# A change to a kernel

A Trainium2 kernel in raw Bass. Each change is traced through the code before it is run; then its result is given, and at the end why.

## The inputs

From the reference program:

~~~python
D_MODEL = 2048
BATCH = 1
SEQ = 256
DEPTH = 2
CHUNK = 64
N_A_LAYERS = DEPTH // 2
N_B_LAYERS = DEPTH - N_A_LAYERS
EPS = 1e-6
DA_HEAD_DIM = 64
DA_V_DIM = 2 * DA_HEAD_DIM
DA_HEADS = D_MODEL // DA_V_DIM
DA_Q_BLOCK = 128
SW_HEAD_DIM = 64
SW_HEADS = D_MODEL // SW_HEAD_DIM
SW_KV_HEADS = SW_HEADS // 8
SW_GROUP = SW_HEADS // SW_KV_HEADS
WINDOW = 128
WINDOW_CHUNKS = WINDOW // CHUNK
BAND = WINDOW_CHUNKS * CHUNK
REL_BUCKETS = 32
REL_MAX_DIST = 128
REL_HEADS = 2 * DA_HEADS
PEER_HEADS = 8
PEER_NKEYS = 128
PEER_EXPERTS = PEER_NKEYS * PEER_NKEYS
PEER_QDIM = 256
PEER_HALF = PEER_QDIM // 2
PEER_TOPK = 16
PEER_TOKEN_BLOCK = 128
kernel_name = 'yoco_diffattn_swa_sinks_peer_trunk'
_drawn_inputs = setup_inputs
def setup_inputs(seed: int = 0):
    key = jax.random.key(seed)
    ks = jax.random.split(key, 24)
    f32 = jnp.float32
    def nrm(k, shape, scale):
        return jax.random.normal(k, shape, f32) * scale
    def gain(k, shape):
        return 1.0 + 0.01 * jax.random.normal(k, shape, f32)
    qkv_out = 4 * DA_HEADS * DA_HEAD_DIM + DA_HEADS * DA_V_DIM
    return {
        'x': nrm(ks[0], (BATCH, SEQ, D_MODEL), 1.0),
        'rel_bias': nrm(ks[1], (REL_BUCKETS, REL_HEADS), 0.5),
        'a_norm': gain(ks[2], (N_A_LAYERS, D_MODEL)),
        'a_w_qkv': nrm(ks[3], (N_A_LAYERS, D_MODEL, qkv_out), D_MODEL ** -0.5),
        'a_q_norm': gain(ks[4], (N_A_LAYERS, DA_HEAD_DIM)),
        'a_k_norm': gain(ks[5], (N_A_LAYERS, DA_HEAD_DIM)),
        'a_lambda': nrm(ks[6], (N_A_LAYERS, 4, DA_HEAD_DIM), 0.1),
        'a_subln': gain(ks[7], (N_A_LAYERS, DA_V_DIM)),
        'a_w_o': nrm(ks[8], (N_A_LAYERS, DA_HEADS * DA_V_DIM, D_MODEL), (DA_HEADS * DA_V_DIM) ** -0.5),
        'kv_norm': gain(ks[9], (D_MODEL,)),
        'kv_w': nrm(ks[10], (D_MODEL, 2 * SW_KV_HEADS * SW_HEAD_DIM), D_MODEL ** -0.5),
        'kv_k_norm': gain(ks[11], (SW_HEAD_DIM,)),
        'b_norm': gain(ks[12], (N_B_LAYERS, D_MODEL)),
        'b_w_q': nrm(ks[13], (N_B_LAYERS, D_MODEL, SW_HEADS * SW_HEAD_DIM), D_MODEL ** -0.5),
        'b_q_norm': gain(ks[14], (N_B_LAYERS, SW_HEAD_DIM)),
        'b_sinks': nrm(ks[15], (N_B_LAYERS, SW_HEADS), 0.5),
        'b_w_o': nrm(ks[16], (N_B_LAYERS, SW_HEADS * SW_HEAD_DIM, D_MODEL), (SW_HEADS * SW_HEAD_DIM) ** -0.5),
        'ffn_norm': gain(ks[17], (DEPTH, D_MODEL)),
        'peer_w_query': nrm(ks[18], (DEPTH, D_MODEL, PEER_HEADS * PEER_QDIM), D_MODEL ** -0.5),
        'peer_sub_keys': nrm(ks[19], (DEPTH, 2, PEER_NKEYS, PEER_HALF), PEER_HALF ** -0.5),
        'peer_u': nrm(ks[20], (DEPTH, PEER_EXPERTS, D_MODEL), D_MODEL ** -0.5),
        'peer_v': nrm(ks[21], (DEPTH, PEER_EXPERTS, D_MODEL), PEER_HEADS ** -0.5),
    }
def setup_inputs(seed=0):
    import zlib
    import numpy as np
    out = dict(_drawn_inputs(seed))
    spreads = {}
    factors = {'a_q_norm': 2.972,
     'a_k_norm': 2.923,
     'a_subln': 2.757,
     'kv_norm': 7.234,
     'kv_k_norm': 8.0,
     'b_norm': 8.0,
     'b_q_norm': 8.0,
     'b_sinks': 8.0}
    for name, (base, spread) in spreads.items():
        noise = np.random.default_rng([zlib.crc32(name.encode()), seed]).standard_normal(out[name].shape)
        drawn = base * np.exp(spread * noise) if base else spread * noise
        out[name] = __import__('jax').numpy.asarray(drawn.astype(out[name].dtype))
    for name, factor in factors.items():
        out[name] = (out[name] * factor).astype(out[name].dtype)
    return out
~~~

## The kernel

This version passes the check below. Parts that the changes do not touch are left out, as marked.

~~~python
import math
from contextlib import ExitStack
import numpy as np
import concourse.bass as bass
from concourse import mybir
F32 = mybir.dt.float32
F32R = mybir.dt.float32r
U32 = mybir.dt.uint32
ALU = mybir.AluOpType
ACT = mybir.ActivationFunctionType
AX = mybir.AxisListType
P = 128
D = 2048
T = 256
TT = T // P
KC = D // P
QKV = 3 * D
NB = 512
# ... lines 19 to 24 left out
HD = 64
KVH = 4
GROUP = MAPS // KVH
CHUNK = 64
BUCKETS = 32
MAX_DIST = 128
RELS = 2 * T - 1
NKEYS = 128
PH = 8
TOPK = 16
EPS = 1e-6
LAM_INIT = 0.8 - 0.6 * math.exp(0.0)
LOWEST = -3.0e38
# ... lines 38 to 43 stand in the diff
for _name, _n, _k in PHASES:
    UNIT0[_name], GROUP0[_name] = _u, _g
    _u += _n * _k
    _g += 0 if _name[0] == "v" else _n
GROUPS = {name: n for name, n, _ in PHASES}
UNITS = {name: n * k for name, n, k in PHASES}
def build(nc, d):
    ctx = ExitStack()
    with ctx:
        def sb(name, shape, dt=F32, c=ctx):
            return c.enter_context(nc.sbuf_tensor(name, shape, dt))
        def sem(name):
            return ctx.enter_context(nc.semaphore(name))
# ... lines 57 to 59 left out
        ident = sb("ident", [P, P])
        iota = sb("iota", [P, P])
# ... lines 62 to 66 left out
        ones = sb("ones", [P, 1])
# ... lines 68 to 77 left out
        pmask = sb("pmask", [P, 3 * P])
        with ExitStack() as c:
            s_sb = sb("s_sb", [P, 3, NB], c=c)
# ... lines 81 to 99 stand in the diff
        sb("hT_pad", [P, KC * 2 * T])
        with ExitStack() as c:
            h = sb("h", [P, TT, D], c=c)
            xn = sb("xn", [P, TT, D], c=c)
            with ExitStack() as c2:
                qkv = sb("qkv", [P, TT, QKV], c=c2)
                bias = sb("bias", [P, MAPS, 3 * P], c=c2)
            with ExitStack() as c2:
# ... lines 108 to 119 left out
                eq = sb("eq", [P, PH * TOPK // 2, TOPK], c=c2)
        with ExitStack() as c:
            act = sb("act", [P, NKEYS, T], c=c)
        ps = ctx.enter_context(nc.psum_tensor("ps", [P, 8, NB], F32))
        landed = [sem(f"landed{k}") for k in range(SLOTS)]
        hi_done = sem("hi_done")
        lo_done = sem("lo_done")
        consumed = sem("consumed")
        evac = sem("evac")
        consts = sem("consts")
        brow_done, brow_stored, toep, mask_in, bias_ready = map(sem, ("brow_done", "brow_stored", "toep", "mask_in", "bias_ready"))
        rel_done, subk_in = sem("rel_done"), sem("subk_in")
        lamp, lame, setup = sem("lamp"), sem("lame"), sem("setup")
        sq_ready, sq_used = sem("sq_ready"), sem("sq_used")
        ms_ready, root_ready, xn_ready = sem("ms_ready"), sem("root_ready"), sem("xn_ready")
        turned, ht_hi, ht_lo = sem("turned"), sem("ht_hi"), sem("ht_lo")
        qk_turned, qk_act, qk_dve, zeroed = sem("qk_turned"), sem("qk_act"), sem("qk_dve"), sem("zeroed")
        scored, s_min, p_ready, a_ready, p_turned, pt_ready, pv_done, o_done = map(
# ... lines 138 to 145 stand in the diff
        stored = sem("stored")
        N_CONST = 21
        def groups(eng, name, body):
            n = GROUPS[name]
            if n <= 4:
                for g in range(n):
                    body(g, g)
                return
# ... lines 154 to 159 stand in the diff
            src = d[name]
            def load(n, k, wait):
                if wait:
                    sp.wait_ge(lo_done, n * 2 + 2 * (UNIT0[name] - SLOTS + 1))
                sp.dma_start(raw[:, k, :], src[n]).then_inc(landed[k], 16)
            for k in range(SLOTS):
                load(k, k, UNIT0[name] > 0)
            with sp.Fori(1, UNITS[name] // SLOTS) as i:
# ... lines 168 to 171 left out
        def split_hi(a, name, half, x):
            h0, k, y = 2 * UNIT0[name], x // 2, x % 2
            if y == 0:
                a.wait_ge(landed[k], (half - x) * (16 // (2 * SLOTS)) + (h0 * 16 // (2 * SLOTS) + 16))
            if not is_first(name, half):
                a.wait_ge(consumed, half + (h0 - SPLITS + 1))
            nc.scalar.activation(whi[:, x % SPLITS, :], raw[:, k, y * HALF:(y + 1) * HALF], ACT.Copy).then_inc(hi_done, 1)
        def split_lo(v, name, half, x):
            h0, k, y = 2 * UNIT0[name], x // 2, x % 2
            v.wait_ge(hi_done, half + (h0 + 1))
            if not is_first(name, half):
                v.wait_ge(consumed, half + (h0 - SPLITS + 1))
            nc.vector.tensor_tensor(wlo[:, x % SPLITS, :], raw[:, k, y * HALF:(y + 1) * HALF],
                                    whi[:, x % SPLITS, :].bitcast(F32), ALU.subtract).then_inc(lo_done, 1)
        def start_hi(a, name):
            for x in range(SPLITS):
                split_hi(a, name, x, x)
        def start_lo(v, name):
            for x in range(SPLITS):
                split_lo(v, name, x, x)
        def started(g, x):
            return isinstance(g, int) and g == 0 and x < SPLITS
        def slot_of(name, k):
            return (GROUP0[name] + k) % 2
        def project_pe(pe, name, n_turned):
            def body(g, k):
                if not (name == "qkv" and isinstance(g, int) and g < 2):
                    pe.wait_ge(evac, g + (GROUP0[name] - 1))
                slot = slot_of(name, k)
                for c in range(KC):
                    if isinstance(g, int) and g == 0:
                        pe.wait_ge(ht_lo, KC * (n_turned - 1) + c + 1)
                    pe.wait_ge(lo_done, g * KC + (2 * UNIT0[name] + c + 1))
                    w_hi, w_lo = whi[:, c % SPLITS, :], wlo[:, c % SPLITS, :]
                    for tt in range(TT):
                        out = ps[:, 2 * slot + tt, :]
                        x_hi, x_lo = hT[:, c, 0, tt * P:(tt + 1) * P], hT[:, c, 1, tt * P:(tt + 1) * P]
                        nc.tensor.matmul(out, x_hi, w_hi, start=(c == 0), stop=False)
                        nc.tensor.matmul(out, x_hi, w_lo, start=False, stop=False)
                        last = nc.tensor.matmul(out, x_lo, w_hi, start=False, stop=(c == KC - 1))
                    last.then_inc(consumed, 1)
            groups(pe, name, body)
        def project_act(a, name):
            def body(g, k):
                for x in range(KC):
                    if not started(g, x):
                        split_hi(a, name, g * KC + x, x % (2 * SLOTS))
            groups(a, name, body)
        def project_dve(v, name, take_out):
            def take(g, k):
                v.wait_ge(consumed, g * KC + (2 * UNIT0[name] + KC))
                for tt in range(TT):
                    last = take_out(g, tt, ps[:, 2 * slot_of(name, k) + tt, :])
                last.then_inc(evac, 1)
            def body(g, k):
                for x in range(KC):
                    if x == SPLITS and not (isinstance(g, int) and g == 0):
                        take(g - 1, k - 1)
                    if not started(g, x):
                        split_lo(v, name, g * KC + x, x % (2 * SLOTS))
            groups(v, name, body)
# ... lines 233 to 239 stand in the diff
                for x in range(GH):
                    if isinstance(g, int) and g == 0:
                        pe.wait_ge(ht_lo, KC * (n_turned - 1) + QUART * (x + 1))
                    pe.wait_ge(lo_done, g * GH + (2 * UNIT0[name] + x + 1))
                    for y in range(QUART):
                        c = QUART * x + y
                        nc.tensor.matmul(ps[:, bank, :], whi[:, x, y * P:(y + 1) * P],
                                         hT[:, c, :, :].rearrange("p s t -> p (s t)"), start=(c == 0), stop=False)
# ... lines 248 to 284 stand in the diff
            root_act(a, r, 1)
        def root_act(a, r, width):
            a.wait_ge(ms_ready, r + 1)
            nc.scalar.activation(gss[:, :, 0:width], gss[:, :, 0:width], ACT.Sqrt).then_inc(root_ready, 1)
        def roots_dve(v, link, r, width, n):
            nc.vector.tensor_scalar(gss[:, :, 0:width], gss[:, :, 0:width], 1.0 / n, EPS, ALU.mult,
                                    ALU.add).then_inc(ms_ready, 1)
            v.wait_ge(root_ready, r + 1)
            link(nc.vector.reciprocal(grs[:, :, 0:width], gss[:, :, 0:width]))
        def rows_norm_dve(v, link, r):
            v.wait_ge(sq_ready, 2 * (r + 1))
            roots_dve(v, link, r, 1, D)
            for tt in range(TT):
                last = nc.vector.tensor_scalar(xn[:, tt, :], h[:, tt, :], grs[:, tt, 0:1], None, ALU.mult)
            last.then_inc(xn_ready, 1)
# ... lines 300 to 304 left out
        def heads_norm_dve(v, link, r, src, squares, n_heads, width, write):
            for tt in range(TT):
                v.wait_ge(sq_ready, 2 * r + tt + 1)
                last = nc.vector.tensor_reduce(gss[:, tt, 0:n_heads], squares.rearrange("p (g e) -> p g e", e=width),
                                               AX.X, ALU.add)
                last.then_inc(sq_used, 1)
            v.wait_ge(sq_used, 2 * (1 + [1, 2, 5, 6].index(r)))
            roots_dve(v, link, r, n_heads, width)
            for tt in range(TT):
                last = write(tt, grs[:, tt, 0:n_heads].unsqueeze(2).to_broadcast([P, n_heads, width]))
            last.then_inc(xn_ready, 1)
        def turn_pe(pe, s, n_xn):
            pe.wait_ge(xn_ready, n_xn)
            for c in range(KC):
                if c >= 4 or s > 0:
                    pe.wait_ge(ht_lo, KC * s + max(c - 3, 0))
                for tt in range(TT):
                    last = nc.tensor.transpose(ps[:, 4 + c % 4, tt * P:(tt + 1) * P], xn[:, tt, c * P:(c + 1) * P], ident[:, :])
                last.then_inc(turned, 1)
        def turn_act(a, s, gain):
            for c in range(KC):
                a.wait_ge(turned, KC * s + c + 1)
                nc.scalar.activation(hT[:, c, 0, :], ps[:, 4 + c % 4, 0:T], ACT.Copy, scale=gain(c)).then_inc(ht_hi, 1)
# ... lines 328 to 358 left out
        def turn_qk_pe(pe, layer, n_xn):
            pe.wait_ge(xn_ready, n_xn)
            for n in range(HEADS + KB[layer]):
# ... lines 362 to 368 left out
                for tt in range(TT):
                    last = nc.tensor.transpose(ps[:, 4 + n % 4, tt * P:(tt + 1) * P], qkv[:, tt, col:col + P], ident[:, :])
                last.then_inc(qk_turned, 1)
        def turn_qk_copy(eng, layer, on_act):
# ... lines 373 to 380 left out
            for b in range(KB[layer]):
                eng.wait_ge(qk_turned, base + HEADS + b + 1)
                src, to = ps[:, 4 + b % 4, 0:T], keys_at(b)
# ... lines 384 to 387 left out
        TILES = [(hp, qt) for hp in range(HEADS) for qt in range(TT)]
# ... lines 389 to 392 left out
        def attend_pe(pe, layer):
            n0 = len(TILES) * layer
# ... lines 395 to 406 left out
            def turn(n):
# ... lines 408 to 414 left out
                for m in range(layer + 1):
                    for kt in range(qt + 1):
                        b = (layer + 1) * kt + m
                        last = nc.tensor.transpose(ps[:, 3 + n % 2, b * P:(b + 1) * P],
                                                   s_sb[:, n % 3, m * T + kt * P:m * T + (kt + 1) * P], ident[:, :])
                last.then_inc(p_turned, 1)
            def weigh(n):
# ... lines 422 to 427 left out
                for m in range(layer + 1):
                    for kt in range(qt + 1):
                        b = (layer + 1) * kt + m
                        last = nc.tensor.matmul(ps[:, 5 + n % 2, m * P:m * P + width],
# ... lines 432 to 441 left out
        def attend_act(a, layer):
            n0 = len(TILES) * layer
            def probs(n):
# ... lines 445 to 447 left out
                for m in range(2):
# ... lines 449 to 452 left out
                    last = nc.scalar.activation(s, s, ACT.Exp, bias=nmx[:, n % 3, m:m + 1], scale=-1.0,
# ... lines 454 to 467 left out
        def attend_dve(v, layer, link):
            n0 = len(TILES) * layer
            v.wait_ge(bias_ready, layer + 1)
            def least(n):
# ... lines 472 to 477 left out
                for m in range(2):
                    start = -LOWEST if layer == 0 else nsink[:, 2 * hp + m:2 * hp + m + 1]
                    last = nc.vector.tensor_tensor_reduce(
# ... lines 481 to 484 left out
            def combine(n):
# ... lines 486 to 494 left out
                s0, s1 = s_sb[:, par, 0:keys], s_sb[:, par, T:T + keys]
                link(nc.vector.tensor_scalar(s1, s1, rden[:, par, 1:2], nlam[:, 0:1], ALU.mult, ALU.mult))
                nc.vector.scalar_tensor_tensor(out=s0, in0=s0, scalar=rden[:, par, 0:1], in1=s1,
                                               op0=ALU.mult, op1=ALU.add).then_inc(a_ready, 1)
            def out(n):
                hp, qt = TILES[n]
                v.wait_ge(pv_done, n0 + n + 1)
                o = ps[:, 5 + n % 2, :]
                if layer == 0:
                    last = nc.vector.tensor_copy(xn[:, qt, hp * P:(hp + 1) * P], o[:, 0:P])
                else:
                    for m in range(2):
                        last = nc.vector.tensor_scalar(xn[:, qt, (2 * hp + m) * HD:(2 * hp + m + 1) * HD],
                                                       o[:, m * P:m * P + HD], rden[:, n % 3, m:m + 1], None, ALU.mult)
                last.then_inc(o_done, 1)
# ... lines 510 to 516 left out
        def sub_scores_pe(pe, layer):
            pe.wait_ge(evac, GROUP0[f"pq{layer}"] + KC)
            pe.wait_ge(subk_in, 16 * (layer + 1))
            for q in range(8):
# ... lines 521 to 523 left out
                for x in range(4):
                    last = nc.tensor.matmul(ps[:, 4 + q % 4, x * P:(x + 1) * P], pqT[:, hp0 + x, tt * P:(tt + 1) * P],
                                            subk[:, (hp0 + x) % 2, :], start=True, stop=True)
                last.then_inc(psc_done, 1)
        def sub_scores_act(a, layer):
            for q in range(8):
                tt, hp0 = q // 4, 4 * (q % 4)
                a.wait_ge(psc_done, 8 * layer + q + 1)
                nc.scalar.copy(sc[:, tt, hp0:hp0 + 4, :].rearrange("p a b -> p (a b)"), ps[:, 4 + q % 4, :]).then_inc(sc_copied, 1)
# ... lines 533 to 540 stand in the diff
            elif x == 1:
                nc.vector.max_index(idx[:, 0:8], vals[:, 0:8], src)
                mark(nc.vector.match_replace(spare, vals[:, 0:8], src, LOWEST))
            elif x == 2:
                mark(nc.vector.max(vals[:, 8:16], spare))
            else:
                mark(nc.vector.max_index(idx[:, 8:16], vals[:, 8:16], spare))
        def select_part(v, layer, mark, marked, g, x):
            v.wait_ge(dve_step, marked())
# ... lines 550 to 570 left out
            if g == 0:
                jflat = jf[:, :, :, :].rearrange("p t h k -> p t (h k)")
                if x == 0:
                    nc.vector.tensor_scalar(ja[:, 0, :, :], jflat, 4, None, ALU.logical_shift_right)
                    mark(nc.vector.tensor_scalar(ja[:, 1, :, :], jflat, TOPK - 1, None, ALU.bitwise_and))
                elif x == 1:
                    mark(nc.vector.tensor_copy(itf[:, :, :, :], it[:, :, :, :]))
                elif x == 2:
# ... lines 579 to 589 stand in the diff
                top = itf[:, tt, :, :].rearrange("p (h two) a -> p h two a", two=2)[:, h4, half, :]
                if step == 0:
                    mark(nc.vector.tensor_tensor(eq[:, :, :], iota[:, 0:TOPK].unsqueeze(1).to_broadcast([P, n, TOPK]),
                                                 jaf[:, half, tt, hh * n:(hh + 1) * n].unsqueeze(2).to_broadcast([P, n, TOPK]),
                                                 ALU.is_equal))
# ... lines 595 to 674 stand in the diff
                    a.wait_ge(consumed, j * GH + (2 * UNIT0[name] - GH))
                nc.scalar.activation(ahi[:, k, :], act[:, j, :], ACT.Copy).then_inc(ahi_ready, 1)
# ... lines 677 to 683 stand in the diff
            def body(j, k):
                v.wait_ge(ahi_ready, j + (n0 + 1))
                if not (isinstance(j, int) and j < 2):
                    v.wait_ge(consumed, j * GH + (2 * UNIT0[name] - GH))
                nc.vector.tensor_tensor(alo[:, k, :], act[:, j, :], ahi[:, k, :].bitcast(F32), ALU.subtract).then_inc(alo_ready, 1)
                for x in range(GH):
                    if not started(j, x):
                        split_lo(v, name, j * GH + x, GH * k + x)
            groups(v, name, body)
            v.wait_ge(consumed, 2 * (UNIT0[name] + UNITS[name]))
            v.wait_ge(h_loaded, 16 * (layer + 1))
            for tt in range(TT):
                for c in range(4):
                    last = nc.vector.tensor_tensor(h[:, tt, c * NB:(c + 1) * NB], h_back[:, tt, c * NB:(c + 1) * NB],
                                                   ps[:, 4 * tt + c, :], ALU.add)
            last.then_inc(h_ready, 1)
        def experts_out_pe(pe, layer):
            name = f"v{layer}"
            n0 = NKEYS * layer
            def body(j, k, first=False, end=False):
                pe.wait_ge(alo_ready, j + (n0 + 1))
                for x in range(GH):
                    pe.wait_ge(lo_done, j * GH + (2 * UNIT0[name] + x + 1))
                    for tt in range(TT):
                        out = ps[:, 4 * tt + x, :]
                        a_hi, a_lo = ahi[:, k, tt * P:(tt + 1) * P], alo[:, k, tt * P:(tt + 1) * P]
                        nc.tensor.matmul(out, a_hi, whi[:, x, :], start=first, stop=False, skip_group_check=True)
                        nc.tensor.matmul(out, a_hi, wlo[:, x, :], start=False, stop=False, skip_group_check=True)
                        last = nc.tensor.matmul(out, a_lo, whi[:, x, :], start=False, stop=end, skip_group_check=True)
                    last.then_inc(consumed, 1)
# ... lines 714 to 731 left out
        def _(g):
            g.dma_start(h[:, :, :], d["x"].rearrange("b (t p) n -> p (b t) n", p=P)).then_inc(consts, 16)
            g.dma_start(ident[:, :], d["ident"]).then_inc(consts, 16)
            g.dma_start(iota[:, :], d["iota"]).then_inc(consts, 16)
# ... lines 736 to 744 left out
            g.dma_start(sink[:, :], d["sinks"].to_broadcast([P, MAPS])).then_inc(consts, 16)
            g.dma_start(qkv[:, 1, 0:4 * HD], d["lam"].to_broadcast([P, 4 * HD])).then_inc(consts, 16)
            g.dma_start(qkv[0:BUCKETS, 1, NB:NB + RELS], d["buckets"]).then_inc(consts, 16)
            g.dma_start(qkv[0:BUCKETS, 1, 2 * NB:2 * NB + MAPS], d["rel"]).then_inc(consts, 16)
            nc.gpsimd.memset(ones[:, :], 1.0)
            g.wait_ge(brow_done, 1)
            g.dma_start(d["brow"], qkv[0:MAPS, 0, 0:RELS].unsqueeze(1).to_broadcast([MAPS, P, RELS])).then_inc(brow_stored, 16)
            g.wait_ge(brow_stored, 16)
            def load_bias(layer):
# ... lines 754 to 760 left out
                nc.gpsimd.tensor_tensor(bias[:, :, :], bias[:, :, :], pmask[:, :].unsqueeze(1).to_broadcast([P, MAPS, 3 * P]),
                                        ALU.add).then_inc(bias_ready, 1)
            def peer_side(layer):
                g.dma_start(subk[:, :, :], d["subk"][layer]).then_inc(subk_in, 16)
# ... lines 765 to 770 stand in the diff
            zero_keys_pool(g, 0)
            peer_side(0)
            g.wait_ge(h_ready, 1)
# ... lines 774 to 781 left out
        def _(a):
            a.wait_ge(consts, 16 * N_CONST)
            a.wait_ge(lamp, 1)
            nc.scalar.activation(lam2[:, :], lam2[:, :], ACT.Exp).then_inc(lame, 1)
# ... lines 786 to 789 left out
            a.wait_ge(evac, GROUP0["o0"])
# ... lines 791 to 800 left out
            a.wait_ge(evac, GROUP0["pq0"])
            rows_norm_act(a, 3)
            start_hi(a, "pq0")
            turn_act(a, 2, gain_of(1))
            columns_act(a, "pq0")
# ... lines 806 to 812 stand in the diff
            start_hi(a, "kv")
            turn_act(a, 3, gain_of(2))
            project_act(a, "kv")
# ... lines 816 to 818 left out
            a.wait_ge(evac, GROUP0["o1"])
# ... lines 820 to 826 left out
            turn_act(a, 5, lambda c: ones[:, 0:1])
            project_act(a, "o1")
            a.wait_ge(evac, GROUP0["pq1"])
            rows_norm_act(a, 7)
            start_hi(a, "pq1")
            turn_act(a, 6, gain_of(4))
            columns_act(a, "pq1")
# ... lines 834 to 840 stand in the diff
            steps = [0]
            def mark(ins):
                steps[0] += 1
                ins.then_inc(dve_step, 1)
            def marked():
                return steps[0]
            def link(ins):
                mark(ins)
                v.wait_ge(dve_step, marked())
# ... lines 850 to 854 left out
            def into_h(g, tt, src):
                to = h[:, tt, g * NB:(g + 1) * NB]
                return nc.vector.tensor_tensor(to, to, src, ALU.add)
            def into_pqT(g, k, both):
                nc.vector.tensor_reduce(pqT[:, g, :], both, AX.X, ALU.add).then_inc(evac, 1)
# ... lines 860 to 862 left out
            nc.vector.tensor_reduce(lam2[:, :], lam[:, :, 0, :], AX.X, ALU.add).then_inc(lamp, 1)
# ... lines 864 to 867 left out
            nc.vector.tensor_scalar(nsink[:, :], sink[:, :], -1.0, None, ALU.mult).then_inc(setup, 1)
# ... lines 869 to 872 left out
            nc.vector.tensor_copy(qkv[0:MAPS, 0, 0:RELS], ps[0:MAPS, 7, 0:RELS]).then_inc(brow_done, 1)
# ... lines 874 to 887 left out
            heads_norm_dve(v, link, 2, o_part, qkv[:, 0, 0:D], HEADS, P, in_place(o_part, HEADS, P))
# ... lines 889 to 891 left out
            rows_norm_dve(v, link, 3)
            start_lo(v, "pq0")
            turn_dve(v, 2, gain_of(1))
# ... lines 895 to 903 stand in the diff
            turn_dve(v, 3, gain_of(2))
            project_dve(v, "kv", into_kv)
            start_lo(v, "bq")
            turn_dve(v, 4, gain_of(3))
            project_dve(v, "bq", into_qkv)
            def doubled(tt, r):
                k = k1_part(tt).rearrange("p (g e) -> p g e", e=HD)
                to = qkv[:, tt, D:D + NB].rearrange("p (g m e) -> p g m e", g=KVH, m=2)
# ... lines 912 to 916 left out
            attend_dve(v, 1, link)
            start_lo(v, "o1")
            turn_dve(v, 5, lambda c: ones[:, 0:1])
            project_dve(v, "o1", into_h)
            rows_norm_dve(v, link, 7)
            start_lo(v, "pq1")
            turn_dve(v, 6, gain_of(4))
# ... lines 924 to 932 stand in the diff
            pe.wait_ge(consts, 16 * N_CONST)
            nc.tensor.matmul(ps[0:MAPS, 7, 0:RELS], qkv[0:BUCKETS, 1, 2 * NB:2 * NB + MAPS], qkv[0:BUCKETS, 1, NB:NB + RELS],
                             start=True, stop=True).then_inc(rel_done, 1)
# ... lines 936 to 938 left out
            attend_pe(pe, 0)
            turn_pe(pe, 1, 3)
            project_pe(pe, "o0", 2)
# ... lines 942 to 950 stand in the diff
            turn_pe(pe, 4, 5)
            project_pe(pe, "bq", 5)
            turn_qk_pe(pe, 1, 7)
            attend_pe(pe, 1)
            pe.wait_ge(o_done, 4 * HEADS)
            turn_pe(pe, 5, 7)
            project_pe(pe, "o1", 6)
# ... lines 958 to 966 stand in the diff
    half = BUCKETS // 2
    exact = half // 2
    n = np.abs(rel)
    nf = np.maximum(n, 1).astype(np.float32)
    large = exact + (np.log(nf / np.float32(exact)) / np.float32(math.log(MAX_DIST / exact)) * (half - exact)).astype(np.int32)
    bucket = np.where(rel > 0, half, 0) + np.where(n < exact, n, np.minimum(large, half - 1))
# ... lines 973 to 988 left out
def kernel(**inputs):
# ... lines 990 to 993 left out
    arrays = {
        "x": x["x"], "rel": x["rel_bias"], "buckets": bucket_one_hot(), "masks": attention_masks(),
        "ident": np.eye(P, dtype=np.float32), "iota": np.tile(np.arange(P, dtype=np.float32), (P, 1)),
# ... lines 997 to 1017 left out
~~~

## The check

Each version is built for the chip and then run in the instruction-level simulator with its race detector on. The run must end, and the outputs must be finite and agree with the reference within bounds. A version can fail by a data race, a semaphore race, a deadlock, NaN or inf, wrong values, a read of memory that it has not written, or a refusal by the build. The simulator fills memory that was never written with NaN and refuses most reads of bytes that still belong to an earlier tile.

## Change 1, to the kernel above

~~~diff
--- before.py
+++ after.py
@@ -38,6 +38,8 @@
 MASKED = -1.0e30
 GT = 4
 MERGES = T // GT
+MID = NKEYS - MERGES
+WHOLE = MID - 2
 PHASES = [("qkv", QKV // NB, 8), ("o0", D // NB, 8), ("pq0", KC, 2), ("u0", NKEYS, 2), ("v0", NKEYS, 2),
           ("kv", 1, 8), ("bq", D // NB, 8), ("o1", D // NB, 8), ("pq1", KC, 2), ("u1", NKEYS, 2), ("v1", NKEYS, 2)]
 UNIT0, GROUP0, _u, _g = {}, {}, 0, 0
@@ -81,19 +83,21 @@
             pt_sb = sb("pt_sb", [P, 2, T], c=c)
         with ExitStack() as c:
             ssum = sb("ssum", [P, 2, T], c=c)
-            sel = sb("sel", [P, 3, TT, PH * TOPK], c=c)
             idxT = sb("idxT", [P, 3, T], c=c)
-        sb("scratch_pad", [P, 4 * NB])
+            with ExitStack() as c2:
+                sel = sb("sel", [P, 3, TT, PH * TOPK], c=c2)
+            w1 = sb("w1", [P, GT, P], c=c)
+            w2 = sb("w2", [P, GT, P], c=c)
+        sb("scratch_pad", [P, 2 * T + 3 * T + 2 * GT * P])
         ssel = sb("ssel", [P, TT * PH])
         rsel = sb("rsel", [P, TT * PH])
+        warm = sb("warm", [P, 1])
         with ExitStack() as c:
             hT = sb("hT", [P, KC, 2, T], F32R, c=c)
         with ExitStack() as c:
             qT = sb("qT", [P, HEADS, T], c=c)
             kbd = sb("kbd", [P, HEADS // 2, 2, T], c=c)
         with ExitStack() as c:
-            w1 = sb("w1", [P, 2, GT, P], c=c)
-            w2 = sb("w2", [P, 2, GT, P], c=c)
             ahi = sb("ahi", [P, 2, T], F32R, c=c)
             alo = sb("alo", [P, 2, T], F32R, c=c)
             h_back = sb("h_back", [P, TT, D], c=c)
@@ -138,8 +142,8 @@
             sem, ("scored", "s_min", "p_ready", "a_ready", "p_turned", "pt_ready", "pv_done", "o_done"))
         h_ready, h_saved, h_loaded = sem("h_ready"), sem("h_saved"), sem("h_loaded")
         psc_done, sc_copied = sem("psc_done"), sem("sc_copied")
-        eg_ready, sel_ready, sel_turned = map(sem, ("eg_ready", "sel_ready", "sel_turned"))
-        gelu_done = sem("gelu_done")
+        diffs_ready, eg_ready, sel_ready, sel_turned = map(sem, ("diffs_ready", "eg_ready", "sel_ready", "sel_turned"))
+        gelu_done, scaled, blank = sem("gelu_done"), sem("scaled"), sem("blank")
         hots_ready, gated, merged = sem("hots_ready"), sem("gated"), sem("merged")
         ahi_ready, alo_ready = sem("ahi_ready"), sem("alo_ready")
         dve_step = sem("dve_step")
@@ -154,6 +158,10 @@
             body(0, 0)
             body(1, 1)
             with eng.Fori(1, n // 2) as i:
+                body(i * 2, 0)
+                body(i * 2 + 1, 1)
+        def pairs(eng, g0, g1, body):
+            with eng.Fori(g0 // 2, g1 // 2) as i:
                 body(i * 2, 0)
                 body(i * 2 + 1, 1)
         def load_units(sp, name):
@@ -233,7 +241,7 @@
             take(GROUPS[name] - 1, GROUPS[name] - 1)
         QUART = HALF // P
         GH = KC // QUART
-        def columns_pe(pe, name, n_turned):
+        def columns_pe(pe, name, n_turned, in_groups=groups):
             def body(g, k):
                 pe.wait_ge(evac, g + (GROUP0[name] - 1))
                 bank = 2 * slot_of(name, k)
@@ -248,37 +256,25 @@
                         last = nc.tensor.matmul(ps[:, bank, 0:T], wlo[:, x, y * P:(y + 1) * P], hT[:, c, 0, :],
                                                 start=False, stop=(c == KC - 1))
                     last.then_inc(consumed, 1)
-            groups(pe, name, body)
-        def columns_act(a, name, after=None):
+            in_groups(pe, name, body)
+        def columns_act(a, name):
             def body(g, k):
                 for x in range(GH):
                     if not started(g, x):
                         split_hi(a, name, g * GH + x, GH * (k % 2) + x)
-                    if x == 1 and after is not None and not (isinstance(g, int) and g < 2):
-                        after(g - 2, k % 2)
             groups(a, name, body)
-            if after is not None:
-                after(GROUPS[name] - 2, 0)
-                after(GROUPS[name] - 1, 1)
-        def columns_dve(v, name, take_out, n_beside=2, beside=None):
-            def take(g, k):
-                v.wait_ge(consumed, g * GH + (2 * UNIT0[name] + GH))
-                both = ps[:, 2 * slot_of(name, k), :].rearrange("p (s t) -> p t s", s=2)
-                take_out(g, k % 2, both)
+        def take_columns(v, name, g, k, take_out):
+            v.wait_ge(consumed, g * GH + (2 * UNIT0[name] + GH))
+            take_out(g, k, ps[:, 2 * slot_of(name, k), :].rearrange("p (s t) -> p t s", s=2))
+        def columns_dve(v, name, take_out):
             def body(g, k):
                 for x in range(GH):
                     if not started(g, x):
                         split_lo(v, name, g * GH + x, GH * (k % 2) + x)
-                    if beside is not None and isinstance(g, int):
-                        beside(g, x)
                 if not (isinstance(g, int) and g == 0):
-                    take(g - 1, k - 1)
-            for g in range(n_beside):
-                body(g, g)
-            with v.Fori(n_beside // 2, GROUPS[name] // 2) as i:
-                body(i * 2, 0)
-                body(i * 2 + 1, 1)
-            take(GROUPS[name] - 1, GROUPS[name] - 1)
+                    take_columns(v, name, g - 1, (k - 1) % 2, take_out)
+            groups(v, name, body)
+            take_columns(v, name, GROUPS[name] - 1, 1, take_out)
         def rows_norm_act(a, r):
             for tt in range(TT):
                 nc.scalar.activation(xn[:, tt, :], h[:, tt, :], ACT.Square, accum_out=gss[:, tt, 0:1]).then_inc(sq_ready, 1)
@@ -533,8 +529,9 @@
         ROWS = TT * 2 * PH
         CANDS = TT * PH
         STEPS = 3 * TT * 2 * 2
-        SELECTING = ROWS + 1 + CANDS + 1 + STEPS
-        SELECTING += SELECTING % 2
+        LOOKUP = ROWS + 1 + CANDS + 1
+        SELECTING = LOOKUP + STEPS // 2
+        GATES = LOOKUP + 4
         def top16_part(mark, x, vals, idx, src, spare):
             if x == 0:
                 mark(nc.vector.max(vals[:, 0:8], src))
@@ -579,11 +576,12 @@
                     mark(nc.vector.tensor_copy(jaf[:, :, :, :], ja[:, :, :, :]))
                 else:
                     sfr = sf[:, :, :, :].rearrange("p t h k -> p (t h) k")
-                    mark(nc.vector.tensor_tensor(gate, sfr, sfr[:, :, 0:1].to_broadcast([P, TT * PH, TOPK]), ALU.subtract))
+                    nc.vector.tensor_tensor(gate, sfr, sfr[:, :, 0:1].to_broadcast([P, TT * PH, TOPK]), ALU.subtract).then_inc(diffs_ready, 1)
                 return
             g -= 1
-            if g < STEPS and x == 0:
-                tt, half, hh, step = g // 12, g // 6 % 2, g // 3 % 2, g % 3
+            if x % 2 == 0:
+                n = 2 * g + x // 2
+                tt, half, hh, step = n // 12, n // 6 % 2, n // 3 % 2, n % 3
                 n = PH * TOPK // 2
                 h4 = slice(hh * PH // 2, (hh + 1) * PH // 2)
                 eq4 = eq[:, :, :].rearrange("p (h k) a -> p h k a", h=PH // 2)
@@ -595,80 +593,141 @@
                 elif step == 1:
                     mark(nc.vector.tensor_tensor(eq4, eq4, top.unsqueeze(2).to_broadcast([P, PH // 2, TOPK, TOPK]), ALU.mult))
                 else:
-                    mark(nc.vector.tensor_reduce(sel[:, half, tt, hh * n:(hh + 1) * n], eq[:, :, :], AX.X, ALU.add))
+                    last = nc.vector.tensor_reduce(sel[:, half, tt, hh * n:(hh + 1) * n], eq[:, :, :], AX.X, ALU.add)
+                    if (tt, half, hh) == (TT - 1, 1, 1):
+                        last.then_inc(sel_ready, 1)
+                    else:
+                        mark(last)
+            elif x == 1:
+                part = LOOKUP + g - GATES - 1
+                if part == 0:
+                    v.wait_ge(eg_ready, layer + 1)
+                    mark(nc.vector.tensor_reduce(ssel[:, :], gate, AX.X, ALU.add))
+                elif part == 1:
+                    mark(nc.vector.reciprocal(rsel[:, :], ssel[:, :]))
+                elif part == 2:
+                    mark(nc.vector.tensor_tensor(gate, gate, rsel[:, :].unsqueeze(2).to_broadcast([P, TT * PH, TOPK]), ALU.mult))
         gate = sel[:, 2, :, :].rearrange("p t (h k) -> p (t h) k", k=TOPK)
-        def gates_dve(v, layer, link):
-            v.wait_ge(eg_ready, layer + 1)
-            link(nc.vector.tensor_reduce(ssel[:, :], gate, AX.X, ALU.add))
-            link(nc.vector.reciprocal(rsel[:, :], ssel[:, :]))
-            nc.vector.tensor_tensor(gate, gate, rsel[:, :].unsqueeze(2).to_broadcast([P, TT * PH, TOPK]), ALU.mult).then_inc(sel_ready, 1)
-            v.wait_ge(sel_turned, layer + 1)
-            for x in range(3):
-                last = nc.vector.tensor_copy(idxT[:, x, :], ps[:, 4 + x, 0:T])
-            link(last)
-        def select_act(a, layer):
-            a.wait_ge(evac, GROUP0[f"u{layer}"] + NKEYS)
-            nc.scalar.activation(sel[:, 2, :, :], sel[:, 2, :, :], ACT.Exp).then_inc(eg_ready, 1)
-        def select_pe(pe, layer):
-            pe.wait_ge(sel_ready, layer + 1)
-            for x in range(3):
-                for tt in range(TT):
-                    last = nc.tensor.transpose(ps[:, 4 + x, tt * P:(tt + 1) * P], sel[:, x, tt, :], ident[:, :])
-            last.then_inc(sel_turned, 1)
-        def merges(eng, body, after=None):
+        def experts_in_pe(pe, layer, n_turned):
+            m0 = MERGES * layer
+            def merge(g, k):
+                b = g - MID
+                pe.wait_ge(hots_ready, g + (m0 - MID + 1))
+                if not (isinstance(g, int) and b < 2):
+                    pe.wait_ge(merged, g + (m0 - MID - 1))
+                for x in range(GT):
+                    last = nc.tensor.matmul(ps[:, 4 + k, x * P:(x + 1) * P], w1[:, x, :], w2[:, x, :], start=True, stop=True)
+                last.then_inc(gated, 1)
+            def in_groups(pe, name, body):
+                body(0, 0)
+                body(1, 1)
+                pairs(pe, 2, SELECTING, body)
+                pe.wait_ge(sel_ready, layer + 1)
+                for x in range(3):
+                    for tt in range(TT):
+                        last = nc.tensor.transpose(ps[:, 4 + x, tt * P:(tt + 1) * P], sel[:, x, tt, :], ident[:, :])
+                last.then_inc(sel_turned, 1)
+                for g in range(SELECTING, MID + 2):
+                    body(g, g % 2)
+                    if g >= MID:
+                        merge(g, g % 2)
+                def both(g, k):
+                    body(g, k)
+                    merge(g, k)
+                pairs(pe, MID + 2, NKEYS, both)
+            columns_pe(pe, f"u{layer}", n_turned, in_groups)
+        def experts_in_act(a, layer):
+            name = f"u{layer}"
+            a.wait_ge(h_saved, 16 * (layer + 1))
+            warm_up = lambda: nc.scalar.activation(warm[:, :], ones[:, :], ACT.Gelu_apprx_tanh)
+            def gelu(g, k, to):
+                a.wait_ge(evac, g + (GROUP0[name] + 1))
+                nc.scalar.activation(to, ssum[:, k, :], ACT.Gelu_apprx_tanh).then_inc(gelu_done, 1)
+            def body(g, k, whole=False):
+                for x in range(GH):
+                    if not started(g, x):
+                        split_hi(a, name, g * GH + x, GH * k + x)
+                    if x == 1 and not (isinstance(g, int) and g < 2):
+                        gelu(g - 2, k, ssum[:, k, :] if whole else act[:, g - 2, :])
             body(0, 0)
             body(1, 1)
-            with eng.Fori(1, MERGES // 2) as i:
-                body(i * 2, 0)
-                body(i * 2 + 1, 1)
-            if after is not None:
-                after(MERGES - 1, 1)
-        def merge_pe(pe, layer):
-            m0 = MERGES * layer
-            def body(b, k):
-                pe.wait_ge(hots_ready, b + (m0 + 1))
-                if not (layer == 0 and isinstance(b, int)):
-                    pe.wait_ge(merged, b + (m0 - 1))
-                for x in range(GT):
-                    last = nc.tensor.matmul(ps[:, 4 + k, x * P:(x + 1) * P], w1[:, k, x, :], w2[:, k, x, :], start=True, stop=True)
-                last.then_inc(gated, 1)
-            merges(pe, body)
-        def merge_dve(v, layer):
-            m0 = MERGES * layer
-            v.wait_ge(consumed, 2 * UNIT0[f"v{layer}"])
-            v.wait_ge(gelu_done, NKEYS * (layer + 1))
-            def merge(b, k):
-                v.wait_ge(gated, b + (m0 + 1))
-                a = act[:, :, bass.ds(b * GT, GT)]
-                nc.vector.tensor_tensor(a, a, ps[:, 4 + k, :].rearrange("p (t j) -> p j t", t=GT), ALU.mult).then_inc(merged, 1)
-            def body(b, k):
-                if not (layer == 0 and isinstance(b, int)):
-                    v.wait_ge(gated, b + (m0 - 1))
-                for x in range(GT):
-                    nc.vector.tensor_scalar(w1[:, k, x, :], iota[:, :], idxT[:, 0, bass.ds(b * GT + x, 1)],
-                                            idxT[:, 2, bass.ds(b * GT + x, 1)], ALU.is_equal, ALU.mult)
-                nc.vector.tensor_tensor(w2[:, k, :, :], iota[:, :].unsqueeze(1).to_broadcast([P, GT, P]),
-                                        idxT[:, 1, bass.ds(b * GT, GT)].unsqueeze(2).to_broadcast([P, GT, P]),
-                                        ALU.is_equal).then_inc(hots_ready, 1)
-                if not (isinstance(b, int) and b == 0):
-                    merge(b - 1, (k - 1) % 2)
-            merges(v, body, merge)
-        def experts_in_act(a, layer):
-            a.wait_ge(h_saved, 16 * (layer + 1))
-            def gelu(g, k):
-                a.wait_ge(evac, g + (GROUP0[f"u{layer}"] + 1))
-                nc.scalar.activation(act[:, g, :], ssum[:, k, :], ACT.Gelu_apprx_tanh).then_inc(gelu_done, 1)
-            columns_act(a, f"u{layer}", gelu)
+            warm_up()
+            pairs(a, 2, GATES, body)
+            a.wait_ge(diffs_ready, layer + 1)
+            nc.scalar.activation(sel[:, 2, :, :], sel[:, 2, :, :], ACT.Exp).then_inc(eg_ready, 1)
+            warm_up()
+            pairs(a, GATES, WHOLE + 2, body)
+            pairs(a, WHOLE + 2, NKEYS, lambda g, k: body(g, k, whole=True))
+            gelu(NKEYS - 2, 0, ssum[:, 0, :])
+            start_hi(a, f"v{layer}")
+            gelu(NKEYS - 1, 1, ssum[:, 1, :])
         def experts_in_dve(v, layer, mark, marked):
-            n0 = NKEYS * layer
+            name = f"u{layer}"
+            n0, m0, s0 = NKEYS * layer, MERGES * layer, (NKEYS - WHOLE) * layer
             def take(g, k, both):
-                if not (isinstance(g, int) and g + n0 < 2):
-                    v.wait_ge(gelu_done, g + (n0 - 1))
+                if not (isinstance(g, int) and g < 2):
+                    if isinstance(g, int) and g < WHOLE + 2:
+                        v.wait_ge(gelu_done, g + (n0 - 1))
+                    else:
+                        v.wait_ge(scaled, g + (s0 - WHOLE - 1))
                 nc.vector.tensor_reduce(ssum[:, k, :], both, AX.X, ALU.add).then_inc(evac, 1)
-            columns_dve(v, f"u{layer}", take, SELECTING, lambda g, x: select_part(v, layer, mark, marked, g, x))
+            def hots(g, first):
+                t0 = (g - MID) * GT
+                if first:
+                    for x in range(GT):
+                        nc.vector.tensor_scalar(w1[:, x, :], iota[:, :], idxT[:, 0, bass.ds(t0 + x, 1)],
+                                                idxT[:, 2, bass.ds(t0 + x, 1)], ALU.is_equal, ALU.mult)
+                else:
+                    nc.vector.tensor_tensor(w2[:, :, :], iota[:, :].unsqueeze(1).to_broadcast([P, GT, P]),
+                                            idxT[:, 1, bass.ds(t0, GT)].unsqueeze(2).to_broadcast([P, GT, P]),
+                                            ALU.is_equal).then_inc(hots_ready, 1)
+            def merge(g, k):
+                v.wait_ge(gated, g + (m0 - MID + 1))
+                if not (isinstance(g, int) and g == MID):
+                    v.wait_ge(scaled, g + (s0 - MID))
+                part = act[:, :, bass.ds((g - MID) * GT, GT)]
+                nc.vector.tensor_tensor(part, part, ps[:, 4 + k, :].rearrange("p (t j) -> p j t", t=GT), ALU.mult).then_inc(merged, 1)
+            def scale(g, k, n_merged):
+                v.wait_ge(gelu_done, g + (n0 + 1))
+                v.wait_ge(merged, n_merged)
+                nc.vector.tensor_tensor(act[:, g, :], act[:, g, :], ssum[:, k, :], ALU.mult).then_inc(scaled, 1)
+            def body(g, k):
+                straight = isinstance(g, int)
+                for x in range(GH):
+                    if not started(g, x):
+                        split_lo(v, name, g * GH + x, GH * k + x)
+                    if straight and g < SELECTING:
+                        select_part(v, layer, mark, marked, g, x)
+                    if straight and g == MID - 1 and x == 0:
+                        v.wait_ge(sel_turned, layer + 1)
+                        for n in range(3):
+                            last = nc.vector.tensor_copy(idxT[:, n, :], ps[:, 4 + n, 0:T])
+                        mark(last)
+                    if straight and g == MID and x == 1:
+                        v.wait_ge(dve_step, marked())
+                    if straight and g == MID + 1 and x == 0:
+                        v.wait_ge(gelu_done, n0 + WHOLE)
+                        v.wait_ge(blank, layer + 1)
+                    if not straight or g > MID:
+                        if x == 0:
+                            merge(g - 1, (k - 1) % 2)
+                        elif x == 1:
+                            scale(g - 3, (k - 3) % 2, g + (m0 - MID))
+                    if (not straight or g >= MID) and x in (1, 2):
+                        hots(g, x == 1)
+                if not (straight and g == 0):
+                    take_columns(v, name, g - 1, (k - 1) % 2, take)
+            for g in range(MID + 2):
+                body(g, g % 2)
+            pairs(v, MID + 2, NKEYS, body)
+            scale(NKEYS - 3, 1, m0 + MERGES - 1)
+            start_lo(v, f"v{layer}")
+            merge(NKEYS - 1, 1)
+            take_columns(v, name, NKEYS - 1, 1, take)
+            scale(NKEYS - 2, 0, m0 + MERGES)
+            scale(NKEYS - 1, 1, m0 + MERGES)
         def experts_out_act(a, layer):
             name = f"v{layer}"
-            start_hi(a, name)
             a.wait_ge(merged, MERGES * (layer + 1))
             def body(j, k):
                 if not (isinstance(j, int) and j < 2):
@@ -677,7 +736,10 @@
                 for x in range(GH):
                     if not started(j, x):
                         split_hi(a, name, j * GH + x, GH * k + x)
-            groups(a, name, body)
+            body(0, 0)
+            body(1, 1)
+            a.wait_ge(scaled, (NKEYS - WHOLE) * (layer + 1))
+            pairs(a, 2, NKEYS, body)
         def experts_out_dve(v, layer):
             name = f"v{layer}"
             n0 = NKEYS * layer
@@ -765,6 +827,8 @@
                 g.wait_ge(evac, GROUP0[f"pq{layer}"])
                 g.dma_start(d["h_store"], h[:, :, :]).then_inc(h_saved, 16)
                 g.wait_ge(h_saved, 16 * (layer + 1))
+                g.wait_ge(sel_ready, layer + 1)
+                nc.gpsimd.memset(act[:, WHOLE:NKEYS, :], 1.0).then_inc(blank, 1)
                 g.wait_ge(consumed, 2 * UNIT0[f"v{layer}"])
                 g.dma_start(h_back[:, :, :], d["h_store"]).then_inc(h_loaded, 16)
             load_bias(0)
@@ -806,7 +870,6 @@
             start_hi(a, "u0")
             sub_scores_act(a, 0)
             experts_in_act(a, 0)
-            select_act(a, 0)
             experts_out_act(a, 0)
             a.wait_ge(h_ready, 1)
             rows_norm_act(a, 4)
@@ -834,7 +897,6 @@
             start_hi(a, "u1")
             sub_scores_act(a, 1)
             experts_in_act(a, 1)
-            select_act(a, 1)
             experts_out_act(a, 1)
         @block.vector
         def _(v):
@@ -895,9 +957,6 @@
             columns_dve(v, "pq0", into_pqT)
             start_lo(v, "u0")
             experts_in_dve(v, 0, mark, marked)
-            gates_dve(v, 0, link)
-            start_lo(v, "v0")
-            merge_dve(v, 0)
             experts_out_dve(v, 0)
             rows_norm_dve(v, link, 4)
             start_lo(v, "kv")
@@ -924,9 +983,6 @@
             columns_dve(v, "pq1", into_pqT)
             start_lo(v, "u1")
             experts_in_dve(v, 1, mark, marked)
-            gates_dve(v, 1, link)
-            start_lo(v, "v1")
-            merge_dve(v, 1)
             experts_out_dve(v, 1)
         @block.tensor
         def _(pe):
@@ -942,9 +998,7 @@
             turn_pe(pe, 2, 4)
             columns_pe(pe, "pq0", 3)
             sub_scores_pe(pe, 0)
-            columns_pe(pe, "u0", 3)
-            select_pe(pe, 0)
-            merge_pe(pe, 0)
+            experts_in_pe(pe, 0, 3)
             experts_out_pe(pe, 0)
             turn_pe(pe, 3, 5)
             project_pe(pe, "kv", 4)
@@ -958,9 +1012,7 @@
             turn_pe(pe, 6, 8)
             columns_pe(pe, "pq1", 7)
             sub_scores_pe(pe, 1)
-            columns_pe(pe, "u1", 7)
-            select_pe(pe, 1)
-            merge_pe(pe, 1)
+            experts_in_pe(pe, 1, 7)
             experts_out_pe(pe, 1)
 def bucket_one_hot():
     rel = np.arange(-(T - 1), T)
~~~

### Trace

1. Hunks in order.
 - Constants: MID = 64, WHOLE = 62.
 - Buffers: `sel` is nested so that `w1`, `w2` (now single, [P,4,128]) take its bytes; the pad grows; `warm` is new; `w1`, `w2` leave the hT alias.
 - Semaphores: `diffs_ready`, `scaled`, `blank`; helper `pairs`.
 - `columns_pe` takes `in_groups`; `columns_act` and `columns_dve` are simplified; `take_columns` is split out.
 - Selection: two lookup steps per group, with gate parts at x == 1.
 - `experts_in_pe/act/dve` absorb the select and merge functions; banks 4 to 6 hold transposes, 4 and 5 merges.
 - `experts_out_act` waits `scaled`; Pool fills act[:, 62:128] with 1.0 and increments `blank`.
 - The engine programs drop the old calls.

2. Space. Scratch: `ssum` 2048 + `idxT` 3072 + `w1` 2048 + `w2` 2048 = 9216 bytes. The pad is (512 + 768 + 1024) * 4 = 9216, formerly 8192. Growth is 1 KiB plus `warm`. The declarations of raw, whi, wlo and the small tiles are left out, so no total can be formed. No finding.

3. Selection counts. ROWS = 32, CANDS = 16, LOOKUP = 50, SELECTING = 50 + 12 = 62, GATES = 54. In groups 50 to 61, `n = 2 * g + x // 2` at x = 0, 2 gives 0 to 23, all 24 steps. n = 23 gives tt 1, half 1, hh 1, step 2, so `last.then_inc(sel_ready, 1)` fires once. Gate parts: `part = LOOKUP + g - GATES - 1` is 0, 1, 2 at groups 55, 56, 57. Each call first does `v.wait_ge(dve_step, marked())`, so every earlier marked step is complete when the last reduce starts. Closed.

4. Could the exponential deadlock? ACT runs groups 2 to 53, waits `diffs_ready` (DVE group 49, x = 3), then increments `eg_ready`; DVE wants it at group 55. ACT's last gelu before that is 51, which needs the take in DVE body 52. No cycle. `warm` reads `ones`, filled by Pool before its `bias_ready` instructions, which reach ACT through DVE. The two writes of `warm` are separated by semaphore chains through `gelu_done` and `diffs_ready`.

5. Do `w1`, `w2` overwrite a live `sel`? PE transposes `sel` after body 61 and increments `sel_turned`. DVE waits for that in group 63, copies `idxT`, marks, and waits `dve_step` in group 64, x = 1, ahead of `hots(64)`. PE merge(64) writes bank 4 only after `hots_ready` ≥ 1, hence after those copies. Closed by `v.wait_ge(sel_turned, layer + 1)`; `v.wait_ge(dve_step, marked())` orders `hots(64)` after the `idxT` copies.

6. Is a single `w1` enough? DVE body 65, x = 0 runs merge(64), waiting `gated` ≥ 1, so PE has read both tiles. Only then does hots(65) write w1 at x = 1 and w2 at x = 2. At g = 127, merge(126) waits `gated` ≥ 63 first. PE merge(66) waits `merged` ≥ 1 for bank 4; merge(127) waits ≥ 62. Closed.

7. Is the Pool memset safe? It waits `sel_ready`, which follows the last selection read. DVE waits `blank` and `gelu_done` ≥ n0 + 62 in group 65 before merge(64), so act[0:62] holds gelu values and act[62:128] holds ones. Each later key is multiplied by its gates and once by its gelu. Where the selection tiles sit is in omitted lines, but the gelu writes to act now stop at key 61. Closed on what is printed.

8. `ssum` reuse. take(64) waits `scaled` ≥ 1, meaning scale(62). take(126) waits ≥ 63, meaning scale(124). Both have the parity being overwritten. take(62) waits `gelu_done` ≥ 61, meaning gelu(60). Closed.

9. Order between `scale` and `merge`, both in-place DVE updates of `act`. scale(g) covers key g for all 256 tokens; merge(g) covers all 128 keys for four tokens, so every pair intersects. Loop trips:
 - body 65: merge(64), no scaled wait; then scale(62), which waits `merged` ≥ 1; scaled becomes 1.
 - body 66: merge(65) waits `scaled` ≥ 1, all issued; scale(63) waits `merged` ≥ 2.
 - body 100: merge(99) waits ≥ 35; scales 62 to 96 are 35, all issued.
 - body 127: merge(126) waits ≥ 62, all issued; scale(124) waits `merged` ≥ 63; scaled becomes 63.
 Each merge in the loop waits for every scale already issued.

10. The tail departs from that cadence: `scale(NKEYS - 3, 1, m0 + MERGES - 1)`, `start_lo(...)`, `merge(NKEYS - 1, 1)`. scale(125) makes increment 64 of `scaled`. merge(127) executes `v.wait_ge(scaled, g + (s0 - MID))` = 127 - 64 = 63 in layer 0, already met by scale(124). It then reads and writes act[:, 0:128, 252:256], including key 125, just written by scale(125).

11. Does another wait cover scale(125)? The `gated` wait depends on PE merge(127), which needs hots(127) from body 127 and `merged` ≥ 62, both before scale(125). `start_lo` waits `hi_done` from ACT's `start_hi`, which follows gelu(126); that needs take(126), again before scale(125). Its `consumed` waits are on u matmuls. The four split_lo instructions increment `lo_done`, but nothing merge(127) waits on depends on those increments. The next wait that would cover it, `scaled` ≥ 64 inside take(127), comes after merge(127).

12. Does the DVE queue close it? The Trainium skill's VectorE page says the drain does not make a same-engine read-after-write safe and a semaphore is the ordering. It also reports that one intervening DVE op removed the stale data on silicon, and four split_lo ops intervene, so wrong numbers are unlikely. That measurement supplies no semaphore edge for a race detector. Layer 1 repeats the gap: the wait is 66 + 63, while scale(125) is 66 + 64.

13. Remaining places. scale(126) and scale(127) wait `merged` ≥ 64. ACT waits `merged` ≥ 64 before `ahi`; the `gated` behind it follows PE body 127, so hT is dead, since matmuls complete in program order. `pairs(a, 2, ...)` follows `scaled` ≥ 66, exactly keys 62 to 127. `alo` reads act after `ahi_ready`. The first v matmul waits `alo_ready`, after take(127) has read its bank. No cycle in the tail: gelu(127) needs take(127), which needs neither gelu(127) nor ACT work after it.

14. Weighing. Counts, banks and aliases close except one. The missing edge from scale(125) to merge(127) does not depend on schedule and is met at the end of u0. Deadlock and wrong values have no support. The forecast is a data race on `act`; the remaining doubt is whether the detector accepts same-queue order across the intervening ops.

Verdict before the run: it fails with a data race (chance of passing: 12 in 100).

### Result

The version failed with a data race.

~~~text
RaceCondition: Single-core race (core 0)
READ(act) without proper synchronization with prior op WRITE(act) which is DVE instruction #2088, but this READ is only synchronized with DVE instructions through #2087.
Prior Instruction I-6283 : DVE TensorTensor wait:S[merged]>=63 out=[dt.float32@act_set+32000:[[32768, 128], [1, 256]]] in=[dt.float32@act_set+32000:[[32768, 128], [1, 256]], dt.float32@ssum_set+256:[[512, 128], [1, 256]]] op=AluOpType.mult  update:S[scaled]++1
Current Instruction I-6298 : DVE TensorTensor wait:S[scaled]>=63 out=[dt.float32@act_set+252:[[32768, 128], [256, 128], [1, 4]]] in=[dt.float32@act_set+252:[[32768, 128], [256, 128], [1, 4]], dt.float32@ps_set+2560:[[4096, 128], [1, 128], [128, 4]]] op=AluOpType.mult  update:S[merged]++1
~~~

## Trying a fix

Steps 10 and 11 found it: I-6283, key 125 at act_set+32000, is scale(125), DVE #2088 and increment 64 of `scaled`; I-6298 is merge(127), still waiting for 63. A repair can supply the count 64 there, and 66 + 64 in layer 1, before that merge.

~~~diff
--- before.py
+++ after.py
@@ -723,4 +723,5 @@
             scale(NKEYS - 3, 1, m0 + MERGES - 1)
             start_lo(v, f"v{layer}")
+            v.wait_ge(scaled, s0 + NKEYS - 2 - WHOLE)
             merge(NKEYS - 1, 1)
             take_columns(v, name, NKEYS - 1, 1, take)
~~~

The new wait is for 128 - 2 - 62 = 64, plus 66 in layer 1, exactly the increment of scale(125). That scale needs gelu(125) and `merged` ≥ 63, both earlier than the tail, so no cycle arises. The count inside merge becomes redundant there. No space changes. The remaining risk is a fault that the early stop hid, in the v0 phase or layer 1; the printed waits there give the right counts, so passing is likely. Chance of passing: 88 in 100.

The patched version passed the check.

The pass confirms that count 64, and 66 + 64 in layer 1, orders merge(127) after scale(125) without a deadlock; the patched version was not run on a chip. The added wait is the missing completion edge, so it cures the fault. It gives up only an overlap of those two updates, which intersect. The same line serves both layers, and the printed code shows no other place to mend.

## Why change 1 failed

The deciding rule, from the message and the Trainium skill's VectorE page, is that queue order on the Vector engine does not order a read after a write. Before the change no scale existed: each merge took its own four tokens, after one `gelu_done` wait for all keys.

On a chip, harm is unlikely: the skill measured that one intervening DVE op removes the stale read, and `start_lo` stands between. That is a measurement, not a guarantee; not run here.

The trace in hindsight. The forecast was right, and steps 10 and 11 decided it. Step 12's "four split_lo" rests on the left-out value of SPLITS, step 3's group offsets on the left-out selection lines, and step 7 on the left-out place of the selection tiles. The result settles the doubt that step 14 left open: the detector does not accept queue order across intervening ops.

To carry over. When a software-pipelined loop with semaphore waits computed from the index is given an unrolled tail in another order, recount each tail wait against the increments of the earlier instructions whose bytes the waiting instruction touches. A Vector instruction that reads bytes which an earlier Vector instruction wrote needs such a wait or an explicit drain as well, unless an earlier wait or drain already covers that write.
